# A change to a kernel

A Trainium2 kernel in raw Bass. Each change is traced through the code before it is run; then its result is given, and at the end why.

## The inputs

From the reference program:

~~~python
D_MODEL = 1024
BATCH = 1
SEQ = 1024
DEPTH = 2
N_META = 16
BLOCK_Q = 128
PAD = BLOCK_Q - N_META
HG_WIDTH = D_MODEL // 2
HG_HEADS = 4
HG_DK = HG_WIDTH // HG_HEADS
HG_DV = HG_WIDTH // HG_HEADS
HG_CHUNK = 64
DA_WIDTH = D_MODEL // 4
DA_HEADS = 4
DA_DV = DA_WIDTH // DA_HEADS
DA_DQK = DA_DV // 2
FX_WIDTH = D_MODEL // 4
FX_HEADS = 4
FX_DH = FX_WIDTH // FX_HEADS
MIX_WIDTH = HG_WIDTH + DA_WIDTH + FX_WIDTH
IN_SIZES = (HG_WIDTH, HG_WIDTH, HG_WIDTH, HG_WIDTH,
            DA_WIDTH, DA_WIDTH, DA_WIDTH,
            FX_WIDTH, FX_WIDTH, FX_WIDTH, FX_HEADS)
IN_WIDTH = sum(IN_SIZES)
N_GROUPS = 4
EXPERTS_PER_GROUP = 8
N_EXPERTS = N_GROUPS * EXPERTS_PER_GROUP
TOP_K = 2
D_EXPERT = D_MODEL // 2
MOE_BLOCK = 128
ROPE_THETA = 10000.0
EPS = 1e-6
NEG = -1e30
TINY = 1e-30
kernel_name = "hymba_hgrn2_diff_fox_hmoe"
_drawn_inputs = setup_inputs
def setup_inputs(seed: int = 0) -> dict:
    key = jax.random.key(seed)
    ks = jax.random.split(key, 20)
    nrm = jax.random.normal
    f32 = jnp.float32
    return {
        "x": nrm(ks[0], (BATCH, SEQ, D_MODEL), f32),
        "meta_tokens": nrm(ks[1], (N_META, D_MODEL), f32),
        "norm_mix": 1.0 + 0.02 * nrm(ks[2], (DEPTH, D_MODEL), f32),
        "w_in": nrm(ks[3], (DEPTH, D_MODEL, IN_WIDTH), f32) * D_MODEL ** -0.5,
        "hgrn_lb": 0.5 * nrm(ks[4], (DEPTH, HG_WIDTH), f32),
        "hgrn_norm": 1.0 + 0.02 * nrm(ks[5], (DEPTH, HG_DV), f32),
        "diff_lambda": 0.1 * nrm(ks[6], (DEPTH, 4, DA_DQK), f32),
        "diff_norm": 1.0 + 0.02 * nrm(ks[7], (DEPTH, DA_DV), f32),
        "fox_bias": 3.0 + 0.1 * nrm(ks[8], (DEPTH, FX_HEADS), f32),
        "fox_norm": 1.0 + 0.02 * nrm(ks[9], (DEPTH, FX_DH), f32),
        "w_out": nrm(ks[10], (DEPTH, MIX_WIDTH, D_MODEL), f32) * MIX_WIDTH ** -0.5,
        "norm_ffn": 1.0 + 0.02 * nrm(ks[11], (DEPTH, D_MODEL), f32),
        "w_group": nrm(ks[12], (DEPTH, D_MODEL, N_GROUPS), f32) * D_MODEL ** -0.5,
        "b_group": 0.01 * nrm(ks[13], (DEPTH, N_GROUPS), f32),
        "w_router": nrm(ks[14], (DEPTH, D_MODEL, N_EXPERTS), f32) * D_MODEL ** -0.5,
        "b_router": 0.01 * nrm(ks[15], (DEPTH, N_EXPERTS), f32),
        "w1": nrm(ks[16], (DEPTH, N_EXPERTS, D_MODEL, D_EXPERT), f32) * D_MODEL ** -0.5,
        "w3": nrm(ks[17], (DEPTH, N_EXPERTS, D_MODEL, D_EXPERT), f32) * D_MODEL ** -0.5,
        "w2": nrm(ks[18], (DEPTH, N_EXPERTS, D_EXPERT, D_MODEL), f32) * D_EXPERT ** -0.5,
        "norm_final": 1.0 + 0.02 * nrm(ks[19], (D_MODEL,), f32),
    }
def setup_inputs(seed=0):
    import zlib
    import numpy as np
    out = dict(_drawn_inputs(seed))
    spreads = {}
    factors = {'b_group': 3.755, 'b_router': 3.046, 'norm_final': 2.835}
    for name, (base, spread) in spreads.items():
        noise = np.random.default_rng([zlib.crc32(name.encode()), seed]).standard_normal(out[name].shape)
        drawn = base * np.exp(spread * noise) if base else spread * noise
        out[name] = __import__('jax').numpy.asarray(drawn.astype(out[name].dtype))
    for name, factor in factors.items():
        out[name] = (out[name] * factor).astype(out[name].dtype)
    return out
~~~

## The kernel

This version passes the check below. Parts that the changes do not touch are left out, as marked.

~~~python
import math
from contextlib import ExitStack
import numpy as np
import concourse.bass as bass
from concourse import mybir
F32 = mybir.dt.float32
I32 = mybir.dt.int32
F32R = mybir.dt.float32r
ALU = mybir.AluOpType
ACT = mybir.ActivationFunctionType
AX = mybir.AxisListType
D = 1024
SEQ = 1024
DEPTH = 2
META = 16
L = META + SEQ
P = 128
T = 1 + SEQ // P
KD = D // P
HEADS = 4
HW = 128
AW = 64
# ... lines 23 to 48 left out
ONE = 1
# ... lines 50 to 66 left out
def bundles(j):
    return [list(range(i, min(i + 4, j + 1))) for i in range(0, j + 1, 4)]
FIRST = [sum(len(bundles(i)) for i in range(j)) for j in range(T + 1)]
BUNDLES = FIRST[T]
ALL = 2 * HEADS
TILES = ALL * T
TURNS = ALL * BUNDLES
def maps_of(n):
    return 2 if n < HEADS else 1
UNITS = [(n, j, c) for n in range(ALL) for j in range(T) for c in range(maps_of(n))]
# ... lines 77 to 82 left out
CUTS = [(0, 260), (260, 520), (520, 780), (780, L)]
PARTS = len(CUTS)
QA = [0]
QD = [0]
for n_ in range(ALL):
# ... lines 88 to 102 left out
    1: [[], [], [], ["a2.2@6"], [], []],
    2: [["g@2"], [], [], [], ["a2.3@6"], []],
    3: [[], [], [], [], ["a3.0@2"], []],
    4: [["a3.1@2"], [], ["a3.2@2"], [], [], []],
    5: [[], [], ["a3.3@2"], [], [], []],
    6: [[], [], ["o@6"], [], ["h@6"], []],
    7: [[], [], ["a0.0@6+", "a0.1@6+"], [], [], []],
    8: [[], [], ["a0.2@6+", "a0.3@6+", "a1.0@2+"], ["a1.1@2+"], ["a1.2@2+"], []]}
DURING_V = [[(0, p) for p in now] for now in (
    ["a0@2"], ["b0@7"], ["a1@2"], ["c0@7"], ["d0@2", "b1@7"], ["e0@2"], ["f0@7", "a2@2"], ["c1@7"], ["d1@2", "b2@7"],
    ["e1@2"], ["f1@7", "a3@2"], ["c2@7"], ["d2@2", "b3@7"], ["e2@2"], ["f2@7", "c3@2"], ["d3@7"], ["e3@2"], ["f3@7"])]
DURING_V[15].append((1, "a0@6"))
DURING_V[17].append((1, "b0@5"))
DURING_V += [[(1, "a1@6")]]
def pieces_at(slot):
    n, at = divmod(slot, T * SLOTS_OF)
    j, s = divmod(at, SLOTS_OF)
    out = [(1, "c0@2"), (1, "d0@6")] if slot == 0 else []
    if not 0 <= n < ALL:
        return out
    for plan in (PLAN_DA, PLAN_FX):
        for piece in plan.get(j, [[]] * SLOTS_OF)[s]:
            target = n + 2 if piece[-1] == "+" else n + 1
            piece = piece.rstrip("+")
            if piece[0] in "ohg":
                mine = (n >= 1 or piece[0] != "g") and (plan is PLAN_DA) == (n + 1 < HEADS)
# ... lines 129 to 134 stand in the diff
    def __init__(self, engine, semaphore, every, base=0):
        self.engine, self.semaphore, self.every, self.base = engine, semaphore, every, ONE + base
    def begin(self, turn):
        self.turn, self.n = turn, 0
        self.last = (self.semaphore, self.base + turn * self.every)
    def made(self, instruction):
        self.n += 1
        instruction.then_inc(self.semaphore, 1)
        self.last = (self.semaphore, self.base + self.turn * self.every + self.n)
    def after(self, semaphore, value):
        self.last = (semaphore, ONE + value)
    def settle(self):
        self.engine.wait_ge(*self.last)
    def end(self):
        assert self.n == self.every, (self.semaphore, self.n, self.every)
def build(nc, A, out, stop=PHASES, depth=DEPTH):
    nc.disable_value_cache = True
    with ExitStack() as ctx:
        def sb(name, shape, dt=F32):
            return ctx.enter_context(nc.sbuf_tensor(name, shape, dt))
        from_one = []
        def signal(name):
            return ctx.enter_context(nc.semaphore(name))
        def sem(name):
            from_one.append(signal(name))
            return from_one[-1]
# ... lines 161 to 195 left out
        with nc.sbuf_tensor("arena", [P, ARENA], F32) as arena:
# ... lines 197 to 225 left out
        QK = s.take(len(LEVELS), L)
# ... lines 227 to 237 left out
        oh = arena[:, x_at:x_at + T * HW].rearrange("p (j v) -> p j v", j=T)
# ... lines 239 to 251 left out
        DK = rounded[:, at:at + L]
        sel = gamma_r[:, :].rearrange("p (a n) -> p a n", a=8)
        at += L
        causal_r, ident_r = (rounded[:, at + i * P:at + (i + 1) * P] for i in range(2))
        at += 2 * P
        dh, dl = (rounded[0:HEADS, at + i * L:at + (i + 1) * L] for i in (1, 2))
        assert at + 3 * L == ROUNDED
        s = Place(SCRATCH + at)
        powers = [s.take(L) for _ in range(4)]
        ffx = powers[0][0:HEADS]
        raw = s.take(wide)
        V = s.take(T, 2 * HEADS * AW)
        WT = s.take(3, 512)
        fl = WT.rearrange("p a b -> p (a b)")[0:HEADS, 0:L]
        cos = s.take(L)
        sin = s.take(L)
        SK, SQ = cos, sin
        swap = s.take(P)
        fx_c = s.take(1 + 1 + HEADS)
        OT = s.take(4 * P + META)
        twice = s.take(AW)
        ah = s.take(T, AW)
        rinv_a = s.take(2, 2 * T)
        w_qk = [mix[:, 0:KD, D - 2 * P + b * P:D - P + b * P] for b in range(2)]
        def weights_in(n, j, c):
            t = n * T + j
# ... lines 278 to 283 stand in the diff
            return OT[:, (j - 1) % 4 * P:(j - 1) % 4 * P + P]
        def fold_of(kind):
            return {"o": range(0, 1), "h": range(1, 5), "g": range(5, T)}[kind]
        s = Place(0)
        w_o = s.take(KD, D)
        s = Place(SCRATCH + 8 * D)
        uT2 = s.take(KD, L)
        mT = s.take(2, KD, P)
        s = Place(SCRATCH + 8 * D + KD * L)
        lgT = s.take(L)
        E = [s.take(T, EXPERTS), s.take(T, EXPERTS)]
        both = s.take(T, EXPERTS)
        assert s.at <= SCRATCH + 8 * D + KD * L + 2 * KD * P
        s = Place(SCRATCH + 8 * D + KD * L + 2 * KD * P)
        w_r = s.take(KD, ROUTES)
        ones = s.take(P)
        earlier = s.take(P)
        b_r = s.take(ROUTES)
        valid = s.take(T)
        first4 = s.take(GROUPS)
        first8 = s.take(PER_GROUP)
        route_c = s.take(SPAN + 4 * T + 2)
        in_span, slot_no = route_c[:, 0:SPAN], route_c[:, SPAN + 4 * T:SPAN + 4 * T + 1]
        half_no = route_c[:, SPAN + 4 * T + 1:SPAN + 4 * T + 2]
        token_no = route_c[:, SPAN:SPAN + 4 * T].rearrange("p (j k a) -> p j k a", k=2, a=2)
        lg = s.take(T, ROUTES)
# ... lines 310 to 341 left out
        after = s.take(1)
# ... lines 343 to 383 left out
        ps = ctx.enter_context(nc.psum_tensor("ps", [P, 8, 512], F32))
# ... lines 385 to 390 left out
        met, passed = signal("met"), signal("passed")
# ... lines 392 to 398 left out
        for which in ("mixn", "ffnn"):
# ... lines 400 to 418 left out
        t_T, t_WT, t_pv, t_oc = sem("t_T"), sem("t_WT"), sem("t_pv"), sem("t_oc")
# ... lines 420 to 445 left out
        def wait_alone(engine, semaphore, value):
            engine.wait_ge(semaphore, value)
            if not isinstance(value, int):
                engine.sem_inc(passed, 1)
# ... lines 450 to 459 left out
        def _(sp):
# ... lines 461 to 492 left out
            for layer in range(depth):
# ... lines 494 to 515 left out
                if stop > 2:
                    for dst, src in ((sel_read, "c_sel"), (swap, "c_swap"), (cos, "c_cos"), (sin, "c_sin"), (fx_c, "c_fx")):
                        sp.dma_start(dst, A[src]).then_inc(v_t, 16)
                    for n in (2, 3, 4, 5):
                        wait_alone(sp, t_proj, ONE + layer * ALL * PARTS + (n - 1) * PARTS)
# ... lines 521 to 528 left out
                    for n in (6, 7):
                        wait_alone(sp, t_proj, ONE + layer * ALL * PARTS + n * PARTS)
                        load_qk(n)
                    load_gamma(A["norm_ffn"][layer])
                    wait_alone(sp, t_proj, ONE + layer * ALL * PARTS + ALL * PARTS)
# ... lines 534 to 591 left out
        def _(act):
# ... lines 593 to 603 left out
            def norm_copy(which, turn, j):
                r = rows(j)
                act.wait_ge(n_tp[which], ONE + turn * 2 * T + 2 * j + 1)
                act.activation((uT, uT2)[which][:, 0:4, cols(j)], ps[:, 2, :].rearrange("p (k n) -> p k n", k=4)[:, :, 0:r],
                               ACT.Copy).then_inc(n_ua[which], 1)
# ... lines 609 to 623 left out
            def piece_act(layer, n, piece):
                kind, bank = piece[0], int(piece[-1])
                if kind in "ohgbf" or piece[2:4] in (".0", ".1", ".2"):
                    return
                x = int(piece[1])
                (lo, hi), H0 = CUTS[x], layer * ALL * PARTS
                ops, done = operands_of(n), layer * QA[ALL] + QA[n]
                if kind == "a" and n < HEADS:
                    act.wait_ge(t_proj, ONE + H0 + n * PARTS + x + 1)
                    act.wait_ge(t_parts, ONE + layer * HEADS * PARTS + n * PARTS + x)
                    act.activation(raw[:, 0:hi - lo], ps[:, bank, 0:hi - lo], ACT.Copy).then_inc(t_raw, 1)
                elif kind == "a":
                    act.wait_ge(t_proj, ONE + H0 + n * PARTS + x + 1)
                    act.activation(ops[1][AW:2 * AW, lo:hi], ps[AW:2 * AW, bank, 0:hi - lo], ACT.Copy).then_inc(t_qa, 1)
                    act.wait_ge(t_qa, ONE + done + 2 * x + 1)
                    act.activation(ops[1][0:AW, lo:hi], ops[1].bitcast(F32)[AW:2 * AW, lo:hi], ACT.Copy)\
                       .then_inc(t_qa, 1)
                else:
                    g = "cde".index(kind)
                    act.wait_ge(t_rep, ONE + layer * HEADS * 4 * PARTS + n * 4 * PARTS + 4 * x + g + 1)
                    act.activation(ops[g][:, lo:hi], ps[:, bank, 0:hi - lo], ACT.Copy).then_inc(t_qa, 1)
            def during_act(layer, at):
                for n, piece in DURING_V[at - 1] if at else []:
                    piece_act(layer, n, piece)
            def pieces_act(layer, slot):
                for n, piece in pieces_at(slot - 1):
                    piece_act(layer, n, piece)
            def decay_act(layer, n):
                act.wait_ge(t_dec, layer * 2 * HEADS * 16 + 2 * HEADS * 16)
                act.activation(operands_of(n)[3], SQ, ACT.Copy, scale=fx_c[:, 2 + n - HEADS:3 + n - HEADS])\
                   .then_inc(t_qa, 1)
            def attend_act(layer):
                U0, G0, J0 = layer * len(UNITS), layer * TURNS, layer * TILES
                def exps(u):
                    n, j, c = UNITS[u]
                    t, r, wide_, side, at = n * T + j, rows(j), META + P * j, side_of(u, j), 2 * j + c
                    act.wait_ge(t_max, ONE + U0 + u + 1)
                    if c == 0 and t >= 3:
                        act.wait_ge(t_T, ONE + G0 + first_turn(t - 2 if t <= HEADS * T else t - 3))
                    act.activation(weights_in(n, j, c)[0:r, 0:wide_], flat[0:r, side:side + wide_], ACT.Exp,
                                   bias=negmax[0:r, at:at + 1], accum_out=rowsum[0:r, at:at + 1]).then_inc(t_P, 1)
                def turned(t, b):
                    n, j = divmod(t, T)
                    g, tiles, r = first_turn(t) + b, bundles(j)[b], rows(j)
                    act.wait_ge(t_T, ONE + G0 + g + 1)
# ... lines 669 to 675 stand in the diff
                    act.wait_ge(t_pv, ONE + G0 + first_turn(t + 1))
                    done = (layer * ALL + n) * 3
                    if j == 0 and n:
                        act.wait_ge(t_row, ONE + done - 2)
                    if j == 1:
                        act.wait_ge(t_row, ONE + done)
                    if j == 5:
                        act.wait_ge(t_row, ONE + done + 2)
                    act.activation(turned_out(j), ps[0:P if j else AW, 7, at:at + rows(j)], ACT.Copy).then_inc(t_oc, 1)
                exps(0)
                exps(1)
                for t in range(TILES + 2):
                    n, j = divmod(t, T)
                    slot = t * SLOTS_OF
                    if j == 4 and 1 <= n < ALL:
                        head_rstd(t_ss, t_a, t_rstd, layer * ALL + n - 1, AW)
                    new = ahead(t) if t < TILES else []
# ... lines 693 to 699 stand in the diff
                    if t >= 2:
                        copy_out(t - 2)
                    pieces_act(layer, slot + 1)
                    if mine:
                        turned(t - 1, 0)
                    pieces_act(layer, slot + 2)
                    if not late:
                        for u in new[1:]:
                            exps(u)
                    pieces_act(layer, slot + 3)
                    if parts_ > 1 or middle:
                        turned(t - 1, 1)
                    pieces_act(layer, slot + 4)
                    if parts_ > 2:
                        turned(t - 1, 2)
                    for u in late:
                        exps(u)
                    pieces_act(layer, slot + 5)
                    if HEADS - 1 <= n < ALL - 1 and j == (6 if n < HEADS else 5):
                        decay_act(layer, n + 1)
                head_rstd(t_ss, t_a, t_rstd, layer * ALL + ALL - 1, AW)
            def head_rstd(ready, own, done, turn, width):
                act.wait_ge(ready, ONE + turn + 1)
                act.activation(lnss[:, :], ss[:, :], ACT.Ln, bias=eps[:, :], scale=1.0 / width).then_inc(own, 1)
                act.wait_ge(own, ONE + turn + 1)
                act.activation(rstd[:, :], lnss[:, :], ACT.Exp, scale=-0.5).then_inc(done, 1)
            for layer in range(depth):
                meet(act, layer, 0)
                if stop > 1:
                    wait_alone(act, s_clean, layer * CLEANS + 2)
                    for head in range(HEADS):
                        t = layer * HEADS + head
                        def copy_ig(j):
                            r = rows(j)
                            act.wait_ge(h_ig, ONE + t * T + j + 1)
                            if j == 0:
# ... lines 736 to 739 left out
                                for q in range(QUARTERS):
                                    done = act.activation(ig[0:META, 0, q * n:(q + 1) * n], ps[quarter(q), 6, 0:n],
                                                          ACT.Copy)
                                done.then_inc(h_igc, 1)
                            else:
                                act.activation(ig[0:r, j, :], ps[0:r, 6 + j % 2, 0:2 * HW], ACT.Copy).then_inc(h_igc, 1)
# ... lines 746 to 774 left out
                        for j in range(T):
                            r = rows(j)
                            if j < T - 1:
                                act.wait_ge(h_ktT, ONE + t * (T - 1) + j + 1)
                                act.wait_ge(h_ds, ONE + t * (T - 1) + max(j - 1, 0))
                                act.activation(KtT[0:r, j % 2, :], ps[0:r, 2, 0:P], ACT.Copy).then_inc(h_ktTc, 1)
# ... lines 781 to 783 left out
                            act.activation(oh[0:r, j, :], ps[0:r, 5, 0:HW], ACT.Copy).then_inc(h_oc, 1)
# ... lines 785 to 791 left out
                if stop > 2:
                    def copy_v(j):
                        act.wait_ge(v_p, ONE + layer * T + j + 1)
                        if j == 0:
                            n = 2 * HEADS * AW // QUARTERS
                            for q in range(QUARTERS):
                                done = act.activation(V[0:META, 0, q * n:(q + 1) * n], ps[quarter(q), 3, 0:n], ACT.Copy)
                            done.then_inc(v_c, 1)
                        else:
                            act.activation(V[:, j, :], ps[:, 3 + j % 2, :], ACT.Copy).then_inc(v_c, 1)
# ... lines 802 to 820 left out
                if stop > 4:
                    steps[1].begin(layer)
                    def copy_mT(j):
                        act.wait_ge(p_tp, ONE + layer * 2 * T + 2 * j + 1)
                        act.wait_ge(p_mm, ONE + layer * T + max(j - 1, 0))
                        act.activation(mT[:, j % 2, 0:4, 0:rows(j)],
                                       ps[:, 6, :].rearrange("p (k n) -> p k n", k=4)[:, :, 0:rows(j)],
                                       ACT.Copy).then_inc(p_ta, 1)
# ... lines 829 to 839 left out
                    for c in range(2):
                        act.activation(lgT[0:ROUTES, c * EARLY:(c + 1) * EARLY], ps[64 * c:64 * c + ROUTES, 3, 0:EARLY],
                                       ACT.Copy).then_inc(r_turn, 1)
                    meet(act, layer, 4)
                if stop > 5:
                    act.wait_ge(r_lg, ONE + layer * 3 + 2)
                    for c in range(2):
                        act.activation(lgT[0:ROUTES, 2 * EARLY + c * P:2 * EARLY + (c + 1) * P],
                                       ps[64 * c:64 * c + ROUTES, 4, 0:P], ACT.Copy).then_inc(r_turn, 1)
# ... lines 849 to 853 left out
                if stop > 6:
# ... lines 855 to 858 left out
                    act.activation(XT[:, 0:4, :].rearrange("p k n -> p (k n)"), ps[:, 5, :], ACT.Copy)\
                       .then_inc(m_xtc, 1)
                    with act.Fori(0, count) as i:
# ... lines 862 to 868 left out
                        act.activation(GT[:, 0:2, :].rearrange("p k n -> p (k n)"), ps[:, 7, 0:2 * P],
                                       ACT.Copy).then_inc(m_gtc, 1)
                        act.wait_ge(m_gt, ONE + t * 3 + 2)
                        act.activation(GT[:, 2:4, :].rearrange("p k n -> p (k n)"), ps[:, 1, 0:2 * P],
                                       ACT.Copy).then_inc(m_gtc, 1)
                        act.wait_ge(m_y[0], ONE + t + 1)
                        act.wait_ge(m_free, ONE + t)
                        act.activation(yb[:, 0, 0:512], ps[:, 3, :], ACT.Copy).then_inc(m_ya, 1)
# ... lines 877 to 880 left out
                        act.activation(XT[:, 0:4, :].rearrange("p k n -> p (k n)"), ps[:, 5, :], ACT.Copy)\
# ... lines 882 to 884 left out
                        act.activation(GT[:, 0:2, :].rearrange("p k n -> p (k n)"), ps[:, 7, 0:2 * P],
                                       ACT.Copy).then_inc(m_gtc, 1)
                        act.wait_ge(m_y[1], ONE + t + 1)
                        act.wait_ge(m_free, ONE + t)
                        act.activation(yb[:, 1, 0:512], ps[:, 3, :], ACT.Copy).then_inc(m_ya, 1)
                    meet(act, layer, 6)
                if stop > 7:
                    steps[0].begin(layer + 1)
                    for j in range(T + 1):
# ... lines 894 to 896 left out
                        if j >= 1:
# ... lines 898 to 900 left out
                            act.activation(uT[:, 4:8, cols(j - 1)],
                                           ps[:, 5, :].rearrange("p (k n) -> p k n", k=4)[:, :, 0:r], ACT.Copy)\
# ... lines 903 to 905 left out
        def _(pe):
# ... lines 907 to 947 left out
            def piece_pe(layer, n, piece):
                kind, bank = piece[0], int(piece[-1])
                opens = piece[2:4] in ("@%d" % bank, ".0") or kind in "ohg"
# ... lines 951 to 954 left out
                if kind in "ohg":
# ... lines 956 to 962 left out
                    pending[bank] = [(t_ah, ONE + (layer * ALL + n) * 3 + "ohg".index(kind) + 1)]
                    return
                x = int(piece[1])
# ... lines 966 to 968 left out
                if kind == "a":
                    part = [2 * int(piece[3]), 2 * int(piece[3]) + 1] if piece[2] == "." else range(KD)
# ... lines 971 to 982 left out
                    else:
                        pending[bank] = [(t_qa, ONE + layer * QA[ALL] + QA[n] + 2 * x + 1),
                                         (t_qd, ONE + layer * QD[ALL] + QD[n] + x + 1)]
# ... lines 986 to 989 left out
                else:
# ... lines 991 to 996 left out
                    if kind == "f":
                        pending[bank] = [(t_qd, ONE + layer * QD[ALL] + QD[n] + x + 1)]
                    else:
                        pending[bank] = [(t_qa, ONE + layer * QA[ALL] + QA[n] + 3 * x + g + 1)]
            def during_pe(layer, at):
                for n, piece in DURING_V[at]:
                    piece_pe(layer, n, piece)
            def pieces_pe(layer, slot):
                for n, piece in pieces_at(slot):
                    piece_pe(layer, n, piece)
            def attend_pe(layer):
                U0, G0, J0 = layer * len(UNITS), layer * TURNS, layer * TILES
                def scores(u):
                    n, j, c = UNITS[u]
                    r, wide_, side, ops = rows(j), META + P * j, side_of(u, j), operands_of(n)
                    if j == 0 and c == 0:
                        pe.wait_ge(t_qa, ONE + layer * QA[ALL] + QA[n + 1])
                        pe.wait_ge(t_qd, ONE + layer * QD[ALL] + QD[n + 1])
                    if n == HEADS and j == 0:
                        pe.wait_ge(t_dk, ONE + layer * 3 + 3)
                    for bank in range(side // BANK, (side + wide_ - 1) // BANK + 1):
                        take_bank(bank)
                        scored[bank] = u
                    if u >= 2:
                        pe.wait_ge(t_P, ONE + U0 + u - (0 if j == T - 1 and c == 1 else 1))
                    pairs_ = [(ops[2 * c], ops[2 * c + 1])] if n < HEADS else \
                        [(ops[0], ops[1]), (ops[0], ops[2]), (ops[3], DK)]
                    for x, y in pieces(side, wide_):
                        for i, (q, k) in enumerate(pairs_):
                            mm = pe.matmul(flat[0:r, side + x:side + y], q[:, cols(j)], k[:, x:y],
                                           start=(i == 0), stop=False, skip_group_check=True)
                        lo = max(x, cols(j).start)
                        if lo < y:
                            at = lo - cols(j).start
                            mm = pe.matmul(flat[0:r, side + lo:side + y], ident_r[:, 0:r], causal_r[:, at:at + y - lo],
                                           start=False, stop=True, skip_group_check=True)
                    mm.then_inc(t_S, 1)
                def turn_weights(t, b):
                    n, j = divmod(t, T)
                    g, r, c0 = first_turn(t) + b, rows(j), LAST[t] - maps_of(n) + 1
                    if b == 0:
                        semaphore, value = (t_W, layer * HEADS * T + t + 1) if n < HEADS else (t_P, U0 + c0 + 1)
                        if j == 0:
# ... lines 1040 to 1053 stand in the diff
                    n, j = divmod(t, T)
                    g, r, at = first_turn(t) + b, rows(j), t % 2 * P
                    wait_alone(pe, t_WT, ONE + G0 + g + 1)
                    if b == 0 and t:
                        wait_alone(pe, t_oc, ONE + J0 + t)
                    for m, i in enumerate(bundles(j)[b]):
                        half, keys = i % 2 * AW, block_of(i, j)[0]
                        mm = pe.matmul(ps[half:half + AW, 7, at:at + r], V[0:keys, i, n * AW:(n + 1) * AW],
                                       WT[0:keys, g % 3, m * P:m * P + r], start=(i < 2), stop=(i >= j - 1),
                                       skip_group_check=True)
                    mm.then_inc(t_pv, 1)
                scored.clear()
                scores(0)
                scores(1)
                for t in range(TILES + 2):
                    n, j = divmod(t, T)
                    slot = t * SLOTS_OF
                    new = ahead(t) if t < TILES else []
                    late = new[1:] if n < HEADS and j == T - 2 else []
                    parts_ = len(bundles((t - 1) % T)) if 1 <= t <= TILES else 0
                    if new:
                        scores(new[0])
                    pieces_pe(layer, slot)
                    if t >= 2:
                        outputs(t - 2, len(bundles((t - 2) % T)) - 1)
                    pieces_pe(layer, slot + 1)
                    if parts_:
                        turn_weights(t - 1, 0)
                    pieces_pe(layer, slot + 2)
                    if not late:
                        for u in new[1:]:
                            scores(u)
                    pieces_pe(layer, slot + 3)
                    if parts_ > 1:
                        turn_weights(t - 1, 1)
                        outputs(t - 1, 0)
                    pieces_pe(layer, slot + 4)
                    if parts_ > 2:
                        turn_weights(t - 1, 2)
                        outputs(t - 1, 1)
# ... lines 1094 to 1100 stand in the diff
                if stop > 1:
                    for head in range(HEADS):
                        t = layer * HEADS + head
                        if head:
                            pe.wait_ge(h_wfq, t * 16 + 16)
                            pe.wait_ge(h_at, ONE + t * T)
                            project(bigps[1], w_fq, 0, HW, chunks(L)[1:2])
                            pe.wait_ge(h_oc, ONE + t * T)
                            project(bigps[1], w_fq, 0, HW, chunks(L)[2:3]).then_inc(h_f, 1)
                        pe.wait_ge(h_ktTc, ONE + t * (T - 1))
                        project(bigps[0], w_fq, HW, 2 * HW, chunks(L)).then_inc(h_q, 1)
                        pe.wait_ge(h_wig, t * 16 + 16)
                        for j in range(T):
                            r = rows(j)
                            pe.wait_ge(h_igc, ONE + t * T + max(j - 1, 0))
                            if j == 1:
                                pe.wait_ge(h_S, ONE + t * (T - 1))
                            for k in range(KD):
                                if j == 0:
                                    n = 2 * HW // QUARTERS
                                    for q in range(QUARTERS):
                                        mm = pe.matmul(ps[quarter(q), 6, 0:n], uT[:, k, cols(0)],
                                                       w_ig[:, k, q * n:(q + 1) * n], start=(k == 0), stop=(k == KD - 1),
                                                       skip_group_check=True)
                                else:
                                    mm = pe.matmul(ps[0:r, 6 + j % 2, 0:2 * HW], uT[:, k, cols(j)], w_ig[:, k, :],
                                                   start=(k == 0), stop=(k == KD - 1), skip_group_check=True)
                            mm.then_inc(h_ig, 1)
                        def levels(j):
# ... lines 1130 to 1134 left out
                            for i, half in enumerate(LEVELS[1:] + [0]):
                                if half >= r:
                                    continue
                                keys, queries = (QK[:, i + 1, :], QK[:, i + 1, :]) if half else (hk, hq)
                                for at in range(0, r, HALF):
                                    block_ = slice(cols(j).start + at, cols(j).start + at + n)
                                    mm = pe.matmul(bigps[j % 2][at:at + n, i * HALF:i * HALF + n], keys[:, block_],
# ... lines 1142 to 1434 left out
        def _(v):
# ... lines 1436 to 1511 left out
            def piece_dve(layer, n, piece):
                kind, bank = piece[0], int(piece[-1])
                if kind in "cde" or piece[2:4] in (".0", ".1", ".2"):
                    return
                if kind in "ohg":
                    tiles, scale = fold_of(kind), rinv_a[:, n % 2, 0:2 * T:2]
                    first, count, done = tiles[0], len(tiles), (layer * ALL + n) * 3 + "ohg".index(kind) + 1
                    v.wait_ge(t_row, ONE + done)
                    if kind == "o":
                        v.tensor_scalar(ah[0:META, 0, :], ps[0:META, bank, 0:AW], scale[0:META, 0:1], None, ALU.mult)\
                         .then_inc(t_ah, 1)
                    else:
                        v.tensor_tensor(ah[:, first:first + count, :],
                                        ps[:, bank, 0:count * AW].rearrange("p (j w) -> p j w", w=AW),
                                        scale[:, first:first + count].unsqueeze(2).to_broadcast([P, count, AW]), ALU.mult)\
                         .then_inc(t_ah, 1)
                    return
                x = int(piece[1])
                (lo, hi), st, ops = CUTS[x], ats, operands_of(n)
                g = n * PARTS + x
                wide_, H0 = hi - lo, layer * HEADS * PARTS + n * PARTS
                if kind == "b":
                    v.wait_ge(t_perm, ONE + H0 + x + 1)
                    if g:
                        v.wait_ge(t_rep, ONE + layer * HEADS * 4 * PARTS + 4 * (g - 1))
                    v.tensor_tensor(rot[g % 2][:, 0:wide_], ps[:, bank, 0:wide_], sin[:, lo:hi], ALU.mult)\
                     .then_inc(t_rot, 1)
                    st.made(v.tensor_tensor(raw[:, 0:wide_], raw[:, 0:wide_], cos[:, lo:hi], ALU.mult))
                    v.wait_ge(t_rot, ONE + H0 + x + 1)
                    st.settle()
                    st.made(v.tensor_tensor(raw[:, 0:wide_], raw[:, 0:wide_], rot[g % 2][:, 0:wide_], ALU.add))
                elif kind == "f":
                    v.wait_ge(t_rep, ONE + 4 * H0 + 4 * x + 4)
                    v.tensor_copy(ops[3][:, lo:hi], ps[:, bank, 0:wide_]).then_inc(t_qd, 1)
                elif kind == "a" and n >= HEADS:
                    v.wait_ge(t_proj, ONE + layer * ALL * PARTS + n * PARTS + x + 1)
                    st.made(v.tensor_scalar(ops[0][0:AW, lo:hi], ps[0:AW, bank, 0:wide_], AW ** -0.5, None, ALU.mult))
                    st.settle()
                    st.made(v.scalar_tensor_tensor(out=ops[0][AW:2 * AW, lo:hi], in0=ps[0:AW, bank, 0:wide_],
                                                   scalar=AW ** -0.5, in1=ops[0].bitcast(F32)[0:AW, lo:hi],
                                                   op0=ALU.mult, op1=ALU.subtract))
                    v.wait_ge(t_qa, ONE + layer * QA[ALL] + QA[n] + 2 * x + 1)
                    st.made(v.tensor_tensor(ops[2][AW:2 * AW, lo:hi], ps[AW:2 * AW, bank, 0:wide_],
                                            ops[1].bitcast(F32)[AW:2 * AW, lo:hi], ALU.subtract))
                    v.tensor_tensor(ops[2][0:AW, lo:hi], ps[AW:2 * AW, bank, 0:wide_],
                                    ops[1].bitcast(F32)[AW:2 * AW, lo:hi], ALU.subtract).then_inc(t_qd, 1)
            def split_dve(layer, n, piece):
                if piece[0] != "b":
                    return
                x, st = int(piece[1]), ats
                wide_, g = CUTS[x][1] - CUTS[x][0], n * PARTS + x
                st.settle()
                st.made(v.tensor_copy(xh[g % 2][:, 0:wide_], raw[:, 0:wide_]))
                st.settle()
                v.tensor_tensor(xl[g % 2][:, 0:wide_], raw[:, 0:wide_], xh[g % 2].bitcast(F32)[:, 0:wide_], ALU.subtract)\
                 .then_inc(t_parts, 1)
            def during_dve(layer, at):
                for n, piece in DURING_V[at - 2] if at >= 2 else []:
                    split_dve(layer, n, piece)
                for n, piece in DURING_V[at - 1] if 1 <= at <= len(DURING_V) else []:
                    piece_dve(layer, n, piece)
            def pieces_dve(layer, slot):
                for n, piece in pieces_at(slot - 2):
                    split_dve(layer, n, piece)
                for n, piece in pieces_at(slot - 1):
                    piece_dve(layer, n, piece)
            def attend_dve(layer):
                U0, G0, J0, st = layer * len(UNITS), layer * TURNS, layer * TILES, ats
                def peak(u):
                    n, j, c = UNITS[u]
                    r, wide_, side, at = rows(j), META + P * j, side_of(u, j), 2 * j + c
                    v.wait_ge(t_S, ONE + U0 + u + 1)
                    v.tensor_reduce(negmax[0:r, at:at + 1], flat[0:r, side:side + wide_], AX.X, ALU.max, negate=True)\
                     .then_inc(t_max, 1)
                def join(t):
                    n, j = divmod(t, T)
                    r, wide_ = rows(j), META + P * j
                    E1, E2 = weights_in(n, j, 0), weights_in(n, j, 1)
                    v.wait_ge(t_P, ONE + U0 + LAST[t] + 1)
                    inverse = rinv_a[0:r, n % 2, 2 * j:2 * j + 2]
                    st.made(v.reciprocal(inverse, rowsum[0:r, 2 * j:2 * j + 2]))
                    st.settle()
                    st.made(v.scalar_tensor_tensor(out=rneg[0:r, j:j + 1], in0=inverse[:, 1:2],
                                                   scalar=neglam_l[0:r, :], in1=rowsum[0:r, 2 * j:2 * j + 1],
                                                   op0=ALU.mult, op1=ALU.mult))
                    st.settle()
                    v.scalar_tensor_tensor(out=E1[0:r, 0:wide_], in0=E2[0:r, 0:wide_], scalar=rneg[0:r, j:j + 1],
                                           in1=E1[0:r, 0:wide_], op0=ALU.mult, op1=ALU.add).then_inc(t_W, 1)
                def turned(t, b):
                    n, j = divmod(t, T)
                    g, tiles, r = first_turn(t) + b, bundles(j)[b], rows(j)
# ... lines 1603 to 1609 stand in the diff
                def finish_squares(n):
                    v.wait_ge(t_ah, ONE + (layer * ALL + n + 1) * 3)
                    if n >= HEADS:
                        v.wait_ge(t_proj, ONE + layer * ALL * PARTS + min(n + 2, ALL) * PARTS)
                    st.made(v.tensor_tensor(mixed(n), ah, ah, ALU.mult))
                    st.settle()
                    v.tensor_reduce(ss[:, :], mixed(n), AX.X, ALU.add).then_inc(t_ss, 1)
                    st.after(t_ss, layer * ALL + n + 1)
                def finish(n):
                    v.wait_ge(t_rstd, ONE + layer * ALL + n + 1)
                    gains = gain_da if n < HEADS else gain_fx
                    st.made(v.tensor_tensor(ah, ah, rstd[:, :].unsqueeze(2).to_broadcast([P, T, AW]),
                                            ALU.mult))
                    st.settle()
                    v.tensor_tensor(mixed(n), ah, gains[:, bass.ds(layer, 1), :].to_broadcast([P, T, AW]),
                                    ALU.mult).then_inc(t_out, 1)
                peak(0)
                peak(1)
                for t in range(TILES + 1):
                    n, j = divmod(t, T)
                    slot = t * SLOTS_OF
                    new = ahead(t) if t < TILES else []
                    late = new[1:] if n < HEADS and j == T - 2 else []
                    mine = t >= 1 and (t - 1) // T >= HEADS
                    parts_ = len(bundles((t - 1) % T)) if mine else 0
                    if new:
                        peak(new[0])
                    pieces_dve(layer, slot)
                    if n < HEADS:
                        join(t)
                    elif t < TILES:
                        v.wait_ge(t_P, ONE + U0 + LAST[t] + 1)
                        st.made(v.reciprocal(rinv_a[0:rows(j), n % 2, 2 * j:2 * j + 1], rowsum[0:rows(j), 2 * j:2 * j + 1]))
                    pieces_dve(layer, slot + 1)
                    if mine:
                        turned(t - 1, 0)
                    pieces_dve(layer, slot + 2)
                    if not late:
# ... lines 1648 to 1653 stand in the diff
                    for u in late:
                        peak(u)
                    pieces_dve(layer, slot + 5)
                    if 1 <= n < ALL and j == 3:
                        finish_squares(n - 1)
                    if 1 <= n < ALL and j == 4:
                        finish(n - 1)
                    if n == HEADS - 1 and j == 0:
                        v.tensor_scalar(SK, SK, 0.0, fx_c[:, 0:1], ALU.mult, ALU.add).then_inc(t_dk, 1)
                        v.tensor_scalar(SQ, SQ, 0.0, fx_c[:, 1:2], ALU.mult, ALU.add).then_inc(t_dk, 1)
                    if n == HEADS - 1 and j == 5:
# ... lines 1665 to 1671 stand in the diff
            for layer in range(depth):
                meet(v, layer, 0)
                if stop > 1:
                    v.memset(ig[:, 0, :], 0.0).then_inc(s_clean, 1)
                    v.memset(AT, 0.0).then_inc(s_clean, 1)
                    v.wait_ge(s_clean, layer * CLEANS + 2)
                    wait_alone(v, h_const, layer * 32 + 32)
                    for head in range(HEADS):
                        t = layer * HEADS + head
                        hg.begin(t)
                        lbc = lb[:, bass.ds(layer, 1), bass.ds(head, 1)].rearrange("p a b -> p (a b)")
                        rc = rest[:, bass.ds(layer, 1), bass.ds(head, 1)].rearrange("p a b -> p (a b)")
                        v.wait_ge(h_gexp, ONE + 6 * t + 3)
                        hg.made(v.tensor_scalar(hX[0], hK, rc, lbc, ALU.mult, ALU.add))
                        hg.settle()
                        hg.made(v.tensor_scalar(hk, hX[0], -1.0, 1.0, ALU.mult, ALU.add))
                        hg.settle()
                        v.tensor_scalar(hX[0], hX[0], TINY, None, ALU.max).then_inc(h_clamped, 1)
                        v.wait_ge(h_logf, ONE + t + 1)
                        v.tensor_tensor_scan(hG, reset, hX[1], 0.0, ALU.mult, ALU.add).then_inc(h_diff, 1)
                        hg.after(h_diff, t * 9 + 1)
                        def halves(x, li, part):
                            n = LEVELS[li]
                            lo = 0 if n < META else META
                            return x[:, lo:L].rearrange("p (b s n) -> p b s n", s=2, n=n)[:, :, part, :]
                        def differences(i):
# ... lines 1698 to 1773 left out
                        squares(hg, oh, osq, h_ss, t)
# ... lines 1775 to 1777 left out
                        hg.made(v.tensor_tensor(oh, oh, rstd[:, :].unsqueeze(2).to_broadcast([P, T, HW]), ALU.mult))
                        hg.settle()
                        hg.made(v.tensor_tensor(oh, oh, gain_hg[:, bass.ds(layer, 1), :].to_broadcast([P, T, HW]),
                                                ALU.mult))
                        hg.settle()
                        v.tensor_tensor(mix[:, :, bass.ds(head * HW, HW)], oh, eg, ALU.mult).then_inc(h_out, 1)
# ... lines 1784 to 2181 left out
~~~

## The check

Each version is built for the chip and then run in the instruction-level simulator with its race detector on. The run must end, and the outputs must be finite and agree with the reference within bounds. A version can fail by a data race, a semaphore race, a deadlock, NaN or inf, wrong values, a read of memory that it has not written, or a refusal by the build. The simulator fills memory that was never written with NaN and refuses most reads of bytes that still belong to an earlier tile. The race detector takes semaphore waits and drains, with what follows from them, as order. Queue order serves between TensorE's matmuls and transposes, except in the row-tile case below; on another engine it does not order a compute instruction's write after an earlier compute instruction's read, whatever the distance. It also counts as data races, when nothing orders them, two engines on one PSUM bank and 32-partition quadrant, reads included; two matmuls from different row tiles of one tiling mode into one bank and quadrant; and two Pool instructions in which different Q7 cores both read or both write the same 16 partitions, the cores being counted from each operand's start partition. A wait on an engine's compute instruction covers its earlier compute instructions. Most reads of SBUF or PSUM bytes last written under another tensor's name are refused, padding included.

## Change 1, to the kernel above

~~~diff
--- before.py
+++ after.py
@@ -129,6 +129,8 @@
             else:
                 mine = target < ALL and (plan is PLAN_DA) == (target < HEADS)
             if mine:
+                if n == ALL - 1 and piece[0] in "oh":
+                    piece = piece[0] + "@2"
                 out.append((n - 1 if piece[0] == "g" else n if piece[0] in "oh" else target, piece))
     return out
 class Steps:
@@ -278,6 +280,8 @@
             if n < HEADS:
                 return powers[3] if c else powers[t % 3]
             return powers[(0, 3, 1, 2)[(t - HEADS * T) % 4]]
+        def turning_bank(n, g):
+            return 6 if n == ALL - 1 and g % 2 else 5
         def turned_out(j):
             if j == 0:
                 return OT[0:AW, 4 * P:4 * P + META]
@@ -669,7 +673,7 @@
                     if g >= 3:
                         act.wait_ge(t_pv, ONE + G0 + g - 2)
                     wide_ = r if j == 0 else P * len(tiles)
-                    act.activation(WT[0:r, g % 3, 0:wide_], ps[0:r, 5, 0:wide_], ACT.Copy).then_inc(t_WT, 1)
+                    act.activation(WT[0:r, g % 3, 0:wide_], ps[0:r, turning_bank(n, g), 0:wide_], ACT.Copy).then_inc(t_WT, 1)
                 def copy_out(t):
                     n, j = divmod(t, T)
                     at = t % 2 * P
@@ -693,7 +697,7 @@
                     late = new[1:] if n < HEADS and j == T - 2 else []
                     mine = 1 <= t <= TILES and (t - 1) // T < HEADS
                     parts_ = len(bundles((t - 1) % T)) if mine else 0
-                    middle = HEADS <= (t - 1) // T < ALL and len(bundles((t - 1) % T)) > 1
+                    middle = HEADS <= (t - 1) // T < ALL - 1 and len(bundles((t - 1) % T)) > 1
                     if new:
                         exps(new[0])
                     pieces_act(layer, slot)
@@ -1040,14 +1044,15 @@
                             wait_alone(pe, semaphore, ONE + value)
                         else:
                             pe.wait_ge(semaphore, ONE + value)
+                    free = G0 + (g - 1 if n == ALL - 1 and j else g)
                     if g >= 1:
                         if j == 0:
-                            wait_alone(pe, t_WT, ONE + G0 + g)
+                            wait_alone(pe, t_WT, ONE + free)
                         else:
-                            pe.wait_ge(t_WT, ONE + G0 + g)
+                            pe.wait_ge(t_WT, ONE + free)
                     for m, i in enumerate(bundles(j)[b]):
                         keys, at = block_of(i, j)
-                        mm = pe.transpose(ps[0:keys, 5, m * P:m * P + r],
+                        mm = pe.transpose(ps[0:keys, turning_bank(n, g), m * P:m * P + r],
                                           weights_in(n, j, 0)[0:r, at], ident[0:r, 0:r])
                     mm.then_inc(t_T, 1)
                 def outputs(t, b):
@@ -1094,7 +1099,7 @@
                     for u in late:
                         scores(u)
                     pieces_pe(layer, slot + 5)
-                piece_pe(layer, ALL - 1, "g@6")
+                piece_pe(layer, ALL - 1, "g@2")
             norm_and_forget(0)
             for layer in range(depth):
                 meet(pe, layer, 0)
@@ -1603,7 +1608,7 @@
                     v.wait_ge(t_T, ONE + G0 + g + 1)
                     v.wait_ge(t_pv, ONE + G0 + g - 2)
                     wide_ = r if j == 0 else P * len(tiles)
-                    v.tensor_copy(WT[0:r, g % 3, 0:wide_], ps[0:r, 5, 0:wide_]).then_inc(t_WT, 1)
+                    v.tensor_copy(WT[0:r, g % 3, 0:wide_], ps[0:r, turning_bank(n, g), 0:wide_]).then_inc(t_WT, 1)
                 def mixed(n):
                     at = 4 * HW + n * AW
                     return mix[:, :, at:at + AW]
@@ -1648,6 +1653,8 @@
                         for u in new[1:]:
                             peak(u)
                     pieces_dve(layer, slot + 3)
+                    if parts_ > 1 and (t - 1) // T == ALL - 1:
+                        turned(t - 1, 1)
                     pieces_dve(layer, slot + 4)
                     if parts_ > 2:
                         turned(t - 1, 2)
@@ -1665,7 +1672,7 @@
                         v.wait_ge(t_rep, ONE + (layer + 1) * HEADS * 4 * PARTS)
                         v.wait_ge(t_dec, layer * 2 * HEADS * 16 + 2 * HEADS * 16)
                         v.tensor_copy(DK, SK).then_inc(t_dk, 1)
-                piece_dve(layer, ALL - 1, "g@6")
+                piece_dve(layer, ALL - 1, "g@2")
                 finish_squares(ALL - 1)
                 finish(ALL - 1)
                 v.wait_ge(t_out, ONE + layer * ALL + ALL)
~~~

### Trace

1. The diff in order.
- `pieces_at`: for slot head 7, pieces "o" and "h" become "o@2" and "h@2" (PSUM bank 6 to 2).
- `turning_bank(n, g)`: bank 6 for head 7 and odd g, otherwise bank 5.
- ACT `turned`: reads `turning_bank`.
- ACT `middle`: head 7 excluded.
- PE `turn_weights`: waits `free` on `t_WT`, and transposes into `turning_bank`.
- PE tail: "g@6" becomes "g@2".
- DVE `turned`: reads `turning_bank`.
- DVE loop: adds `turned(t - 1, 1)` for head 7.
- DVE tail: "g@2".

2. Counts. `bundles(j)` has 1 entry for j=0..3, 2 for j=4..7 and 3 for j=8, so BUNDLES = 4+8+3 = 15. Head 7 has g = 105..119 and head 6 ends at g = 104. Bank 6 gets 105, 107, ..., 119 and bank 5 gets 106, ..., 118. Writers and readers call the same function with the same (n, g), where g excludes no per-layer term on one side only: G0 is added only in waits. The parity therefore agrees in both layers.

3. Is every head-7 bundle copied exactly once? ACT has `mine` false (its test is head < HEADS), so `parts_` is 0, and `middle` is false. DVE has `mine` true: b=0 always, b=1 through `parts_ > 1 and (t - 1) // T == ALL - 1`, b=2 through `parts_ > 2`. For j=8 that is three copies, for j=4 two, for j=0 one. For heads 4..6, ACT keeps b=1 and DVE does b=0 and b=2. `t_WT` still rises by 15 per head.

4. Does the looser wait protect the banks?
- g=105 (j=0): `free` = G0+105, so copies 0..104 are complete.
- g=106 (j=1) into bank 5: `free` = 105. The bank's last reader is copy 104, which is done.
- g=107 into bank 6: `free` = 106, so copies 0..105 are done, and 105 was the reader of bank 6.
- g=112: `free` = 111 covers copy 110. g=119: `free` = 118 covers copy 117, the last reader of bank 6.

The lag of two matches the alternation of two banks.

5. Can different increments meet the lower value? In head 7 all `t_WT` increments come from DVE, in order. At the boundary, copy 103 is ACT's (head 6, j=8, b=1) and copy 104 is DVE's. Turn 104 on PE waits for 104, thus after copy 103, and turn 105 waits for 105 before DVE can make copy 105. The counts stay one ordered chain.

6. Who else touches bank 6 when turn 105 writes it? `turn_weights` does not call `take_bank`, so `pending[6]` is not consulted. The turn is issued in iteration 64. In slots of head 7, pieces "a" have target 8 or 9, and `target < ALL` drops them. In slots of head 6, those with "+" have target 8 and are dropped.
- Head 6's "h@6" at j=6 is read by DVE in iteration 60. DVE's copy 104 comes later, in iteration 63, and PE has waited for it.
- The "a" pieces for head 7 are read by ACT and DVE. `scores` for head 7, j=0, waits for all of that head's `t_qa` and `t_qd` (`QA[n + 1]`, `QD[n + 1]`) before the turn.

So both reader engines are ordered ahead of the first transposition into bank 6. The "o", "h" and final "g" of head 7 no longer go there.

7. Does bank 2 take "o" and "h" safely? `ahead` is not printed, but with two initial units and one per later FX tile, the scores of head 7's tile 71 (j=8) are issued at the start of iteration 69. That is before "o@2" at j=6, slot 2. No later scores exist. `opens` is true for "o", "h" and "g", so the opening code in the omitted lines 951 to 954 runs as it does for head 6's "g@2". Those lines, which presumably consult `scored[2]`, cannot be read. A wait on tile 71's `t_P` would cover its exp, and its peak through `t_max`.

Between the pieces, `pending[bank]` is set to the `t_ah` value of "o", then of "h". Head 6's "g@2" at j=2 leaves its own `t_ah` entry. All users share the key 2, so nothing is missed by the key changing from 6. DVE parses the bank from `piece[-1]`, so it reads bank 2 too. Widths fit: "o" is 64 columns, "h" and "g" are 4*64 = 256.

8. Can the tile-71 wait close a cycle? PE at "o@2" would need ACT's `exps` of tile 71. ACT runs it first in iteration 69, needing `t_max` (DVE's first action of iteration 69, after the scores already issued) and `t_T >= ONE + G0 + first_turn(68)`, the turns through tile 67, issued in iteration 68. No cycle.

9. Does the added DVE copy close one? Take iteration 68 (tile 67, j=4, g=109 and 110).
- PE issues outputs(66), g=108, then turn 109, then turn 110 (waiting for copies 0..108), then outputs 109 (waiting for copy 109).
- DVE copies 109 after turn 109 and `t_pv` 107, then 110 after turn 110 and `t_pv` 108, i.e. outputs through g=107.

Everything waited for is earlier on PE.

Iteration 72 (tile 71, g=117, 118, 119):
- DVE's copy 119 needs `t_pv` 117, i.e. outputs through g=116, issued before turn 117.
- Outputs 117 needs `t_oc` for tiles through 70. `copy_out(70)` is in ACT's iteration 72, after outputs(70) on PE at its start.

In iteration 69, DVE handles "o" in `pieces_dve(slot + 3)` just before the new copy. PE issued "o" at slot 2, before turn 1, and PE's later "h" waits for that same DVE read. This order also advances.

10. Is WT safe? Slot g%3 was last read by outputs g-3, and `t_pv >= G0+g-2` covers that. It also orders DVE's g=106 after ACT's copy 103 in slot 1, because PE read between them. PE reads WT only after the full `ONE + G0 + g + 1` in `outputs`.

11. Did ACT rely on the waits lost with its b=1 copies? `exps` names its own `t_T`: at tile t it requires turns through tile t-4, the previous user of its four-way buffer. `copy_out` waits on `t_pv` and `t_row` itself. Rowsum reuse is ordered through `t_max`, because DVE's reciprocal of the previous head precedes the peak. Nothing else leaned on them.

12. Operand rules. A DVE `tensor_copy` from fp32 PSUM to SBUF is legal. The Trainium skill's PSUM page makes a collision a matter of bank and quadrant. DVE reads bank 5 while PE writes bank 6, which are different banks; bank 7 is ACT's copy-out and is unchanged. The transposes all start at partition 0, so no second row tile arises. An accumulation group's first matmul clears a bank's written bits, but bank 6 holds only transposes by then and bank 2 no live scores.

13. After attention, the last readers of banks 2, 5 and 6 are all DVE, before its final `finish`, whose end it awaits with `t_out`. The next phase's opening lines are omitted. The output work needs `mix` from `t_out`, which is later than those reads. A stale `pending` entry can only name a count already reached.

14. Weighing. No printed line yields a fault. The riskiest access is turn 105 into bank 6 without `take_bank`; it is closed by `wait_alone(pe, t_WT, ONE + free)` with DVE's copy 104 behind it, plus head 7's `t_qa`/`t_qd` waits in `scores`. The residual risk is the omitted opening code for bank 2 and the phase after attention, where a data race would be the form. The forecast is that the version passes.

Verdict before the run: it passes the check (chance of passing: 87 in 100).

### Result

The version passed the check.

## Why change 1 passed

A near version failed with a semaphore race:

~~~text
SemaphoreRace: PE (I-8156) waits for semaphore $177 t_WT >= 111, which can be met by DVE (I-16329) (incremented it to 111) and also by Activation (I-2024) (incremented it to 112): on hardware the wait may pass after either.
~~~

From that version to this one:

~~~diff
--- before.py
+++ after.py
@@ -698,5 +698,5 @@
                     mine = 1 <= t <= TILES and (t - 1) // T < HEADS
                     parts_ = len(bundles((t - 1) % T)) if mine else 0
-                    middle = HEADS <= (t - 1) // T < ALL and len(bundles((t - 1) % T)) > 1
+                    middle = HEADS <= (t - 1) // T < ALL - 1 and len(bundles((t - 1) % T)) > 1
                     if new:
                         exps(new[0])
@@ -1654,4 +1654,6 @@
                             peak(u)
                     pieces_dve(layer, slot + 3)
+                    if parts_ > 1 and (t - 1) // T == ALL - 1:
+                        turned(t - 1, 1)
                     pieces_dve(layer, slot + 4)
                     if parts_ > 2:
~~~

The risky spot is a head-7 tile with two turns. `free` lets PE issue a turn before the previous bundle's copy is done. With `G0` = 0, tile 67 has g = 109 and 110. Turn 110 waits for `t_WT` >= 110 only, which covers copies through 108.

In the near version, DVE made copy 109 (to 111) and ACT made copy 110 (to 112). ACT waited on `t_T` and `t_pv`, neither of which covers copy 109 or PE's wait for 111, which PE reaches after turn 110. PE's wait for 111 could therefore be met by either engine, as the message says. That wait is likely the one in `outputs` for g = 109, `wait_alone(pe, t_WT, ONE + G0 + g + 1)`. The message does not name the line.

The older wait of `ONE + G0 + g` made turn 110 follow copy 109, so ACT's copy came after DVE's.

Here `HEADS <= (t - 1) // T < ALL - 1` removes ACT's copy. `if parts_ > 1 and (t - 1) // T == ALL - 1:` gives it to DVE, so one engine makes all 15 head-7 increments in order. Parity in `turning_bank` matches the lag of two, and turn 105 still waits for copy 104. The deciding rule comes from the message: a semaphore wait must not be satisfiable by either of two unordered increments of different engines.

The trace in hindsight. Step 5 decided it: "In head 7 all `t_WT` increments come from DVE, in order", backed by the count in step 3 of one copy per bundle. The near run confirms that this ownership is what matters. Steps 4 and 10 recount correctly for the two banks and the three WT slots. Step 7 rested on the unprinted `ahead` and the omitted opening code of a piece, and step 13 on the omitted next phase. The pass settles both for the simulator; on a chip this is not run.

To carry over. When a PE wait on a shared semaphore is loosened by one turn to use a second PSUM bank, check which engine makes each neighbouring increment: the old full wait may have been the only order between two engines' increments.
